# A change to a kernel

A Trainium2 kernel in Tile. Each change is traced through the code before it is run; then its result is given, and at the end why.

## The inputs

From the reference program:

~~~python
D_MODEL = 2048
BATCH = 1
SEQ = 256
DEPTH = 1
D_MIX = D_MODEL
GM_GROUPS = 8
GM_DIM = 128
GM_WIDTH = GM_GROUPS * GM_DIM
CHUNK = 128
NA_HEADS = 16
HEAD_DIM = 64
NA_WIDTH = NA_HEADS * HEAD_DIM
IN_WIDTH = 2 * GM_WIDTH + 3 * NA_WIDTH
GRID_W = 64
NA_ROWS = 8
NA_COLS = 16
N_KEYS = 128
N_EXPERTS = N_KEYS * N_KEYS
PEER_HEADS = 8
PEER_QDIM = 256
PEER_QHALF = PEER_QDIM // 2
PEER_TOPK = 16
PEER_CHUNK = 128
ALPHA = (2.0 * DEPTH) ** 0.25
BETA = (8.0 * DEPTH) ** -0.25
LN_EPS = 1e-5
kernel_name = "hymba_gmlp_natten_peer_deepnorm"
_first_inputs = setup_inputs
_narrow_inputs = setup_inputs
~~~

The reference program's inputs, by name, type and shape:

~~~text
x: float32 [1, 256, 2048]
w_in: float32 [1, 2048, 5120]
b_in: float32 [1, 5120]
v_norm_g: float32 [1, 1024]
v_norm_b: float32 [1, 1024]
w_spatial: float32 [1, 8, 128, 128]
b_spatial: float32 [1, 8, 128]
rpb: float32 [1, 16, 15, 31]
w_out: float32 [1, 2048, 2048]
b_out: float32 [1, 2048]
ln1_g: float32 [1, 2048]
ln1_b: float32 [1, 2048]
peer_wq: float32 [1, 2048, 2048]
peer_subkeys: float32 [1, 8, 2, 128, 128]
peer_u: float32 [1, 16384, 2048]
peer_v: float32 [1, 16384, 2048]
ln2_g: float32 [1, 2048]
ln2_b: float32 [1, 2048]
~~~

## The kernel

This version passes the check below.

~~~python
from contextlib import ExitStack
import numpy as np
import concourse.bass as bass
import concourse.tile as tile
from concourse import mybir
from concourse._compat import with_exitstack
F32 = mybir.dt.float32
F32R = mybir.dt.float32r
I32 = mybir.dt.int32
BF16 = mybir.dt.bfloat16
U32 = mybir.dt.uint32
AF = mybir.ActivationFunctionType
OP = mybir.AluOpType
AX = mybir.AxisListType
P = 128
T = 256
D = 2048
KD = D // P
GRP = 8
NH = 16
HD = 64
PH = 8
TK = 16
NKEY = 128
ALPHA = 2.0 ** 0.25
EPS = 1e-5
LOW = -3.0e38
RAW_BUFS = 5
LOOK = 3
MORE = 4
DENSE = 3
CAP = (49, 28, 28)
FIRST = (0, CAP[0], CAP[0] + CAP[1])
NB = sum(CAP)
VBUFS = 5
NONE = 128.0 * 200
LAST = 3
HEAD = 3
KEPT1 = 2
EARLY = 0
VEC_PER_UNIT = 0.64
class Unit:
    __slots__ = ("mm", "pre", "post", "early", "dest", "src")
    def __init__(self, mm, pre=None, post=None, early=None, dest=None):
        self.mm, self.pre, self.post, self.early, self.dest = mm, pre, post, early, dest
@with_exitstack
def tile_encoder_block(ctx: ExitStack, tc: tile.TileContext, a, out):
    nc = tc.nc
    vec, act, pool, pe = nc.vector, nc.scalar, nc.gpsimd, nc.tensor
    const = ctx.enter_context(tc.tile_pool(name="const", bufs=1))
    xsp = ctx.enter_context(tc.tile_pool(name="xsp", bufs=1))
    rawp = ctx.enter_context(tc.tile_pool(name="rawp", bufs=RAW_BUFS))
    hlp = ctx.enter_context(tc.tile_pool(name="hlp", bufs=LOOK + 1))
    dram = ctx.enter_context(tc.tile_pool(name="dram", bufs=1, space=bass.MemoryType.DRAM))
    psp = ctx.enter_context(tc.tile_pool(name="psp", bufs=1, space=bass.MemoryType.PSUM))
    ctx.enter_context(tc.manual_schedule())
    def bank(i):
        return psp.tile([P, 512], F32, name=f"bank{i}", tag=f"bank{i}")
    def const_tile(shape, name, dt=F32):
        return const.tile(shape, dt, name=name, tag=name)
    def load_const(name, shape, src):
        t = const_tile(shape, name)
        pool.dma_start(t, src)
        return t
    def row_bcast(ap1d, n):
        return bass.AP(tensor=ap1d.tensor, offset=ap1d.offset, ap=[[0, P], [1, n]])
    loads, units = [], []
    fin = {"rest": [], "rest1": []}
    def add_stream(src, us):
        assert len(us) == 2 * src.shape[0]
        for i, u in enumerate(us):
            u.src = (0, len(loads) + i // 2, i % 2)
        for r in range(src.shape[0]):
            loads.append(src[r])
        units.extend(us)
    state = dict(split=0, mm=0, load=0, out=0)
    raws, HL = {}, {}
    vraws = {}
    lanes = {}
    posts = []
    def emit_load():
        r = state["load"]
        if r >= len(loads):
            return
        raws[r] = [rawp.tile([P, 1024], F32, name="raw", tag="raw"), 2]
        if r >= 2:
            nc.sync.dma_start(raws[r][0], loads[r])
        elif r == 1:
            for q, h in ((0, 0), (1, 0), (1, 1), (0, 1)):
                nc.sync.dma_start(raws[q][0][:, h * 512:(h + 1) * 512], loads[q][:, h * 512:(h + 1) * 512])
        state["load"] += 1
    def emit_split():
        n = state["split"]
        if n >= len(units):
            return
        if units[n].early:
            units[n].early()
        kind, r, h = units[n].src
        src = vraws if kind else raws
        raw = src[r][0][:, h * 512:(h + 1) * 512]
        if units[n].dest:
            H, L = units[n].dest()
        else:
            p = hlp
            if more:
                p = more["p"] if more["n"] > LOOK else hlp
                more["n"] = (more["n"] + 1) % (LOOK + 1 + MORE)
            H = p.tile([P, 512], F32R, name="H", tag="H")
            L = p.tile([P, 512], F32R, name="L", tag="L")
        if len(H.shape) == 3:
            raw = raw.rearrange("p (k t) -> p k t", t=T)
        act.activation(H, raw, AF.Copy)
        vec.tensor_tensor(L, raw, H.bitcast(F32), op=OP.subtract)
        HL[n] = (H, L)
        state["split"] += 1
        src[r][1] -= 1
        if src[r][1] == 0:
            del src[r]
            if kind:
                emit_values()
            else:
                emit_load()
    more = {}
    credit = {"v": 0.0}
    def step_lanes():
        credit["v"] = min(credit["v"] + VEC_PER_UNIT, VEC_PER_UNIT)
        for key in list(lanes):
            if key[:2] == "to" and credit["v"] <= -0.6:
                continue
            q = lanes[key]
            while q:
                try:
                    credit["v"] -= next(q[0]) or 0.0
                    break
                except StopIteration:
                    q.pop(0)
            if not q:
                del lanes[key]
    def add_bg(key, gen):
        lanes.setdefault(key, []).append(gen)
    def drain_lanes():
        while lanes:
            step_lanes()
    def flush_posts():
        now = posts[:]
        del posts[:]
        for f in now:
            f()
    def run_units(upto):
        while state["mm"] < upto:
            n = state["mm"]
            ahead = 0
            while state["split"] < len(units):
                u = units[state["split"]]
                if state["split"] > n and ahead == 2 or not u.dest and state["out"] > LOOK + (MORE if more else 0):
                    break
                state["out"] += not u.dest
                ahead += 1
                emit_split()
            u = units[n]
            if u.pre:
                u.pre()
            H, L = HL.pop(n)
            state["out"] -= not u.dest
            if u.mm:
                u.mm(H, L)
            flush_posts()
            if u.post:
                posts.append(u.post)
            state["mm"] += 1
            step_lanes()
    xs = {}
    def new_x():
        xs["X"] = xsp.tile([P, KD, 2, T], F32R, name="xHL", tag="xHL")
        xs["H"], xs["L"] = xs["X"][:, :, 0, :], xs["X"][:, :, 1, :]
    new_x()
    def stationary_units(bank_of, finish):
        st = {}
        us = []
        for j in range(4):
            def pre(j=j):
                if j == 0:
                    st["ps"] = bank_of()
            def mm(H, L, j=j):
                ps = st["ps"]
                for i in range(4):
                    k = 4 * j + i
                    h, l = H[:, i * P:(i + 1) * P], L[:, i * P:(i + 1) * P]
                    pe.matmul(ps, lhsT=h, rhs=xs["X"][:, k].rearrange("p j t -> p (j t)"),
                              start=k == 0, stop=False)
                    pe.matmul(ps[:, T:], lhsT=l, rhs=xs["H"][:, k, :], start=False, stop=k == KD - 1)
            us.append(Unit(mm, pre=pre, post=(lambda: finish(st.pop("ps"))) if j == 3 else None))
        return us
    def moving_unit(sH, sL, dst, first, last, tbs=(0, 1)):
        def mm(H, L):
            for tb in tbs:
                h, l, ps = sH(tb), sL(tb), dst(tb)
                pe.matmul(ps, lhsT=h, rhs=H, start=first, stop=False)
                pe.matmul(ps, lhsT=l, rhs=H, start=False, stop=False)
                pe.matmul(ps, lhsT=h, rhs=L, start=False, stop=last)
        return mm
    pre_stack = ExitStack()
    prem = pre_stack.enter_context(tc.tile_pool(name="prem", bufs=1))
    mixH = prem.tile([P, KD, T], F32R, name="mixH")
    mixL = prem.tile([P, KD, T], F32R, name="mixL")
    res = prem.tile([P, 2, D], F32, name="res")
    q_stack = ExitStack()
    preq = q_stack.enter_context(tc.tile_pool(name="preq", bufs=1))
    qT = preq.tile([P, GRP, T], F32, name="qT")
    kT = preq.tile([P, GRP, T], F32, name="kT")
    val = preq.tile([P, 2, 1024], F32, name="val")
    vg = preq.tile([P, 2, 1024], F32, name="vg")
    uT = preq.tile([P, GRP, T], F32, name="uT")
    wsT = preq.tile([P, GRP, P], F32, name="wsT")
    bsb = preq.tile([P, GRP, P], F32, name="bsb")
    vng = preq.tile([P, 1024], F32, name="vng")
    vnb = preq.tile([P, 1024], F32, name="vnb")
    rr = {"n": 0}
    free_banks = [0, 1, 2, 7]
    def next_bank():
        i = free_banks[rr["n"] % 4]
        rr["n"] += 1
        return bank(i)
    def halves(ps, then):
        t = const.tile([P, T], F32, name="half", tag="w", bufs=3)
        act.activation(t, ps[:, T:], AF.Copy)
        then(ps[:, :T], t)
    def q_finish(b):
        def f(ps):
            def add(p, t):
                vec.scalar_tensor_tensor(t, p, binT[:, b:b + 1], t, op0=OP.add, op1=OP.add)
                vec.tensor_scalar(qT[:, b, :], t, HD ** -0.5, None, op0=OP.mult)
            halves(ps, add)
        return f
    def k_finish(b):
        def f(ps):
            halves(ps, lambda p, t: vec.scalar_tensor_tensor(kT[:, b, :], p, binT[:, 8 + b:9 + b], t,
                                                             op0=OP.add, op1=OP.add))
            if b == 0:
                add_bg("att1", pause(4))
            for h in range(2):
                add_bg("att%d" % h, attention(h, 2 * b + h))
        return f
    def u_finish(b):
        def f(ps):
            halves(ps, lambda p, t: vec.tensor_tensor(uT[:, b, :], p, t, op=OP.add))
            posts.append(lambda: act.activation(uT[:, b, :], uT[:, b, :], AF.Gelu, bias=binT[:, 16 + b:17 + b],
                                                scale=1.0))
        return f
    def moving_units(cg, dest, after):
        st = {}
        us = []
        def fin():
            for tb in range(2):
                vec.tensor_tensor(dest(tb), st[tb], st["b"], op=OP.add)
            if after:
                after()
        for k in range(KD):
            def pre(k=k):
                if k == 0:
                    st[0], st[1] = next_bank(), next_bank()
                    st["b"] = preq.tile([P, 512], F32, name="brow", tag="brow", bufs=1)
                    nc.sync.dma_start(st["b"], row_bcast(a["b_row"][cg], 512))
            us.append(Unit(
                moving_unit(lambda tb, k=k: xs["H"][:, k, tb * P:(tb + 1) * P],
                            lambda tb, k=k: xs["L"][:, k, tb * P:(tb + 1) * P],
                            lambda tb: st[tb], k == 0, k == KD - 1),
                pre=pre, post=fin if k == KD - 1 else None))
        return us
    def ln_scale(st, n):
        mv = const.tile([P, 2], F32, name="mv", tag="mv", bufs=2)
        vec.bn_aggr(mv, st[:, :n, :])
        sd = const.tile([P, 1], F32, name="sd", tag="sd", bufs=2)
        act.activation(sd, mv[:, 1:2], AF.Sqrt, bias=epst, scale=1.0)
        rs = const.tile([P, 1], F32, name="rs", tag="rs", bufs=2)
        vec.reciprocal(rs, sd)
        return mv, rs
    att_stack = ExitStack()
    attp = att_stack.enter_context(tc.tile_pool(name="attp", bufs=2))
    biases = {}
    def load_bias(h):
        if h < NH and h not in biases:
            t = attp.tile([P, 2, T], F32, name="abias", tag="abias", bufs=3)
            nc.sync.dma_start(t, a["bias"][h])
            biases[h] = t
    def attention(lane, h):
        j, o = h // 2, HD * (h % 2)
        sb, tb_ = (3, 4) if lane == 0 else (5, 6)
        load_bias(h)
        bt = biases[h]
        sc = bank(sb)
        for qb in range(2):
            pe.matmul(sc[:, qb * T:(qb + 1) * T], lhsT=qT[o:o + HD, j, qb * P:(qb + 1) * P],
                      rhs=kT[o:o + HD, j, :], start=True, stop=True)
        yield
        s2 = attp.tile([P, 2, T], F32, name="s2", tag="s2")
        mx = attp.tile([P, 2], F32, name="mx", tag="mx")
        sm = attp.tile([P, 2], F32, name="sm", tag="sm")
        for qb in range(2):
            vec.tensor_tensor_reduce(out=s2[:, qb, :], in0=sc[:, qb * T:(qb + 1) * T], in1=bt[:, qb, :],
                                     scale=1.0, scalar=LOW, op0=OP.add, op1=OP.max, accum_out=mx[:, qb:qb + 1])
        nm = attp.tile([P, 2], F32, name="nm", tag="nm")
        vec.tensor_scalar(nm, mx, -1.0, None, op0=OP.mult)
        load_bias(h + 2)
        yield
        for qb in range(2):
            act.activation(s2[:, qb, :], s2[:, qb, :], AF.Exp, bias=nm[:, qb:qb + 1], scale=1.0,
                           accum_out=sm[:, qb:qb + 1])
        yield
        rc = attp.tile([P, 2], F32, name="rc", tag="rc")
        vec.reciprocal(rc, sm)
        for qb in range(2):
            vec.tensor_scalar(s2[:, qb, :], s2[:, qb, :], rc[:, qb:qb + 1], None, op0=OP.mult)
        yield
        tp = bank(tb_)
        for qb in range(2):
            for kb in range(2):
                pe.transpose(tp[:, kb * T + qb * P:kb * T + (qb + 1) * P], s2[:, qb, kb * P:(kb + 1) * P], ident)
        yield
        pT = attp.tile([P, 2, T], F32, name="pT", tag="pT")
        act.activation(pT.rearrange("p k q -> p (k q)"), tp, AF.Copy)
        yield
        pv = bank(tb_)
        for kb in range(2):
            pe.matmul(pv[o:o + HD, :T], lhsT=val[:, kb, h * HD:(h + 1) * HD], rhs=pT[:, kb, :],
                      start=kb == 0, stop=kb == 1)
        yield
        act.activation(mixH[o:o + HD, GRP + j, :], pv[o:o + HD, :T], AF.Copy)
        yield
        vec.tensor_tensor(mixL[o:o + HD, GRP + j, :], pv[o:o + HD, :T],
                          mixH[o:o + HD, GRP + j, :].bitcast(F32), op=OP.subtract)
    def pause(n):
        for _ in range(n):
            yield
    def v_norm():
        for tb in range(2):
            act.activation(vg[:, tb, :], vg[:, tb, :], AF.Gelu)
        yield
        yield
        mr = []
        for tb in range(2):
            st = const.tile([P, 2, 6], F32, name="bst", tag="bst", bufs=2)
            for c in range(2):
                vec.bn_stats(st[:, c, :], vg[:, tb, c * 512:(c + 1) * 512])
                yield
            mr.append(ln_scale(st, 2))
        for tb in range(2):
            mv, rs = mr[tb]
            for c in range(2):
                s = slice(c * 512, (c + 1) * 512)
                vec.scalar_tensor_tensor(vg[:, tb, s], vg[:, tb, s], mv[:, 0:1], vng[:, s],
                                         op0=OP.subtract, op1=OP.mult)
                yield
                vec.scalar_tensor_tensor(vg[:, tb, s], vg[:, tb, s], rs, vnb[:, s], op0=OP.mult, op1=OP.add)
                yield
        yield from pause(12)
        for g in range(GRP):
            yield from spatial(g)
    def spatial(g):
        ps = bank(5 + g % 2)
        for n in range(2):
            pe.matmul(ps[:, n * P:(n + 1) * P], lhsT=vg[:, n, g * P:(g + 1) * P], rhs=wsT[:, g, :],
                      start=True, stop=True)
        yield
        sv = attp.tile([P, 2, P], F32, name="sv", tag="sv")
        vec.tensor_tensor(sv, ps[:, :T].rearrange("p (n q) -> p n q", n=2),
                          bsb[:, None, g, :].to_broadcast([P, 2, P]), op=OP.add)
        mx = attp.tile([P, T], F32, name="mixraw", tag="mixraw")
        vec.tensor_tensor(mx, sv.rearrange("p n q -> p (n q)"), uT[:, g, :], op=OP.mult)
        yield
        act.activation(mixH[:, g, :], mx, AF.Copy)
        yield
        vec.tensor_tensor(mixL[:, g, :], mx, mixH[:, g, :].bitcast(F32), op=OP.subtract)
        yield
    mixps = {}
    def wout_units(dcs, held=0):
        us = []
        for k in range(KD):
            keep = k >= KD - held
            for dc in dcs:
                def pre(k=k, dc=dc):
                    if k == 0:
                        for tb in range(2):
                            mixps[tb, dc] = bank((0, 1, 2, 7, 3, 4, 5, 6)[dc * 2 + tb])
                def mm(H, L, k=k, dc=dc, keep=keep):
                    def part(tbs):
                        moving_unit(lambda tb: mixH[:, k, tb * P:(tb + 1) * P],
                                    lambda tb: mixL[:, k, tb * P:(tb + 1) * P],
                                    lambda tb: mixps[tb, dc], k == 0, k == KD - 1, tbs)(H, L)
                    if keep:
                        part((0,))
                        fin["rest1"].append(lambda: part((1,)))
                    else:
                        part((0, 1))
                us.append(Unit(
                    mm, pre=pre,
                    dest=(lambda k=k: [lnp.tile([P, 512], F32R, name="%s%d" % (q, k)) for q in ("wH", "wL")]) if keep else None,
                    post=(lambda dc=dc: add_bg("mix", mix_done(dc))) if k == KD - 1 and not held else None))
        return us
    def mix_done(dc, tbs=(0, 1)):
        for tb in tbs:
            s = res[:, tb, dc * 512:(dc + 1) * 512]
            vec.tensor_tensor(s, mixps[tb, dc], s, op=OP.add)
            yield
            vec.bn_stats(x1st[tb][:, dc, :], s)
            yield
    x1st = {}
    scores = {}
    top = {}
    got = {}
    seen = {}
    def wq_finish(b):
        def f(ps):
            qs = topp.tile([P, T], F32, name="qs", tag="qs", bufs=2)
            halves(ps, lambda p, t: vec.tensor_tensor(qs, p, t, op=OP.add))
            def later():
                yield
                sp = bank(6)
                for tb in range(2):
                    pe.matmul(sp[:, tb * P:(tb + 1) * P], lhsT=qs[:, tb * P:(tb + 1) * P], rhs=subT[:, b, :],
                              start=True, stop=True)
                yield
                act.activation(scores["s"][:, :, b, :], sp[:, :T].rearrange("p (t n) -> p t n", t=2), AF.Copy)
                if b % 2 == 1:
                    for tb in range(2):
                        add_bg("topk", topk(tb, b // 2))
                yield
            add_bg("score", later())
        return f
    def count_seen(tb, h, c, A, B):
        yield from pause(5)
        for k in range(PH):
            pe.matmul(seen[tb][:, :NKEY], lhsT=A[:, k, :], rhs=B[:, k, :], start=h == 0 and c == 0 and k == 0,
                      stop=h == PH - 1 and c == 1 and k == PH - 1)
        got["seen"] = got.get("seen", 0) + 1
        yield
    def topk(tb, h):
        def tile_(shape, name, dt=F32):
            return topp.tile(shape, dt, name=name, tag="%s%d" % (name, tb), bufs=1)
        tv, ti, tif = tile_([P, 2, TK], "tv"), tile_([P, 2, TK], "ti", U32), tile_([P, 2, TK], "tif")
        for p in range(2):
            s = scores["s"][:, tb, 2 * h + p, :]
            s2 = tile_([P, NKEY], "s2k")
            vec.max(tv[:, p, 0:8], s)
            vec.max_index(ti[:, p, 0:8], tv[:, p, 0:8], s)
            vec.match_replace(out=s2, in_to_replace=tv[:, p, 0:8], in_values=s, imm_value=LOW)
            yield 0.7
            vec.max(tv[:, p, 8:16], s2)
            vec.max_index(ti[:, p, 8:16], tv[:, p, 8:16], s2)
            yield 0.5
        vec.tensor_copy(tif, ti)
        cand, cand2 = tile_([P, TK, TK], "cand"), tile_([P, TK * TK], "cand2")
        vec.tensor_tensor(cand, tv[:, 0, :, None].to_broadcast([P, TK, TK]),
                          tv[:, 1, None, :].to_broadcast([P, TK, TK]), op=OP.add)
        yield 0.45
        cf = cand.rearrange("p a b -> p (a b)")
        best = top["best"][:, tb, h, :]
        pos = tile_([P, TK], "pos", U32)
        vec.max(best[:, 0:8], cf)
        vec.max_index(pos[:, 0:8], best[:, 0:8], cf)
        yield 0.7
        vec.match_replace(out=cand2, in_to_replace=best[:, 0:8], in_values=cf, imm_value=LOW)
        vec.max(best[:, 8:16], cand2)
        yield 0.7
        vec.max_index(pos[:, 8:16], best[:, 8:16], cand2)
        pp = tile_([P, 2, TK], "pp", U32)
        vec.tensor_scalar(pp[:, 0, :], pos, 4, None, op0=OP.logical_shift_right)
        vec.tensor_scalar(pp[:, 1, :], pos, 15, None, op0=OP.bitwise_and)
        pf = tile_([P, 2, TK], "pf")
        vec.tensor_copy(pf, pp)
        yield 0.65
        for p in range(2):
            oh = cand if p == 0 else cand2.rearrange("p (a b) -> p a b", b=TK)
            vec.tensor_tensor(oh, pf[:, p, :, None].to_broadcast([P, TK, TK]),
                              iota[:, None, 0:TK].to_broadcast([P, TK, TK]), op=OP.is_equal)
            vec.tensor_tensor(oh, oh, tif[:, p, None, :].to_broadcast([P, TK, TK]), op=OP.mult)
            yield 0.7
            vec.tensor_reduce(top["i%d" % p][:, tb, h, :], oh, axis=AX.X, op=OP.add)
            yield 0.35
        if tb not in seen:
            seen[tb] = bank((2, 7)[tb])
        for c in range(2):
            s = slice(c * PH, (c + 1) * PH)
            A, B = [topp.tile([P, PH, NKEY], BF16, name="hot%d" % p, tag="hot%d" % p, bufs=4) for p in range(2)]
            for p, o in enumerate((A, B)):
                vec.tensor_tensor(o, iota[:, None, :].to_broadcast([P, PH, NKEY]),
                                  top["i%d" % p][:, tb, h, s, None].to_broadcast([P, PH, NKEY]), op=OP.is_equal)
                yield 1.1
            add_bg("seen", count_seen(tb, h, c, A, B))
            yield
        got[h] = got.get(h, 0) + 1
        if got[h] == 2:
            add_bg("gate", gate_head(h))
    tab = [dram.tile([NKEY * P + 1, 2 * P], F32, name="tab%d" % tb) for tb in range(2)]
    gate, put, hput = {}, {}, {0: [], 1: []}
    def after(i, js):
        for j in js:
            tc.add_manual_dep(i, j.name, mybir.DependencyInfo(mybir.DependencyClass.Sync, mybir.DependencyReason.DATA),
                              reason="the table's order")
    def apart(tb, i):
        tc.declare_no_dep(i, group="tab%d" % tb, reason="places that differ")
        tc.add_to_no_dep_group("tab%d" % tb, i)
        return i
    def zero_table():
        z = preq.tile([P, T], F32, name="zero", tag="zero")
        pool.memset(z, 0.0)
        for tb in range(2):
            nc.sync.dma_start(tab[tb][0:1, :], z[0:1, :])
        for c in range(16):
            for tb in range(2):
                yield from pause(4)
                nc.sync.dma_start(tab[tb][1 + c * 1024:1 + (c + 1) * 1024, 0:P].rearrange("(p r) t -> p r t", r=8),
                                  z[:, None, 0:P].to_broadcast([P, 8, P]))
    def gate_head(h):
        b = top["best"][:, :, h, :]
        e = topp.tile([P, 2, TK], F32, name="ge", tag="ge", bufs=2)
        vec.tensor_tensor(e, b, b[:, :, 0:1].to_broadcast([P, 2, TK]), op=OP.subtract)
        act.activation(e, e, AF.Exp)
        pl = topp.tile([P, 2, TK], F32, name="pl", tag="pl", bufs=2)
        for tb in range(2):
            vec.tensor_scalar(pl[:, tb], top["i0"][:, tb, h, :], float(2 * P), tcol, op0=OP.mult, op1=OP.add)
        vec.scalar_tensor_tensor(gate["i"][:, :, h, :], top["i1"][:, :, h, :], float(2 * P * P), pl, op0=OP.mult, op1=OP.add)
        yield
        sm = topp.tile([P, 2], F32, name="gs", tag="gs", bufs=2)
        vec.tensor_reduce(sm, e, axis=AX.X, op=OP.add)
        vec.reciprocal(sm, sm)
        vec.tensor_tensor(gate["g"][:, :, h, :], e, sm[:, :, None].to_broadcast([P, 2, TK]), op=OP.mult)
        yield
        now = {0: [], 1: []}
        for k in range(TK):
            for tb in range(2):
                i = apart(tb, pool.indirect_dma_start(
                    out=tab[tb].rearrange("e (t o) -> (e t) o", o=1),
                    out_offset=bass.IndirectOffsetOnAxis(ap=gate["i"][:, tb, h, k:k + 1], axis=0),
                    in_=gate["g"][:, tb, h, k:k + 1], in_offset=None, compute_op=OP.add).ins)
                now[tb].append(i)
        for tb in range(2):
            after(now[tb][0], put.get(tb, []))
            put[tb] = now[tb]
        top["done"] = top.get("done", 0) + 1
    def u_finish_block(b):
        def f(ps):
            held = {}
            def add(p, t):
                vec.tensor_tensor(t, p, t, op=OP.add)
                held["t"] = t
            halves(ps, add)
            def gelu():
                s = upp.tile([P, T], F32, name="hs", tag="hs", bufs=3)
                act.activation(s, held["t"], AF.Gelu)
                for tb in range(2):
                    hput[tb].append(apart(tb, nc.scalar.dma_start(tab[tb][1 + b * P:1 + (b + 1) * P, P:],
                                                                  s[:, tb * P:(tb + 1) * P]).ins))
                if b == NKEY - 1:
                    more_tabs()
            posts.append(gelu)
        return f
    lists = {}
    def make_lists():
        f = lp.tile([P, 2, NKEY], F32, name="f")
        for tb in range(2):
            vec.tensor_scalar(f[:, tb, :], seen[tb][:, :NKEY], 0.0, None, op0=OP.is_gt)
        vec.memset(f[:, :, :DENSE], 0.0)
        cls = lp.tile([P, 3, NKEY], BF16, name="cls")
        vec.tensor_tensor(cls[:, 0, :], f[:, 0, :], f[:, 1, :], op=OP.mult)
        for j in range(2):
            vec.tensor_tensor(cls[:, 1 + j, :], f[:, j, :], cls[:, 0, :], op=OP.subtract)
        yield 1.4
        yield
        sums = bank(2)
        for k in range(3):
            pe.matmul(sums[:, k * P:(k + 1) * P], lhsT=cls[:, k, :], rhs=ones, start=True, stop=True)
        yield
        tot = lp.tile([P, 3, P], BF16, name="tot")
        act.activation(tot.rearrange("p k b -> p (k b)"), sums[:, :3 * P], AF.Copy)
        yield
        yield
        place, count = bank(3), bank(7)
        for k in range(3):
            s = slice(k * P, (k + 1) * P)
            pe.matmul(place[:, s], lhsT=less, rhs=cls[:, k, :], start=True, stop=False)
            pe.matmul(place[:, s], lhsT=tot[:, k, :], rhs=less, start=False, stop=True)
        for k in range(3):
            pe.matmul(count[:, 16 * k:16 * k + 16], lhsT=tot[:, k, :], rhs=ones[:, :16], start=True, stop=True)
        yield
        w = [lp.tile([P, NKEY], F32, name="w%d" % k) for k in range(3)]
        for k in range(3):
            vec.scalar_tensor_tensor(w[k], place[:, k * P:(k + 1) * P], 128.0 * FIRST[k] - NONE, cls[:, k, :],
                                     op0=OP.add, op1=OP.mult)
        yield 0.9
        vec.tensor_tensor(w[0], w[0], w[1], op=OP.add)
        vec.scalar_tensor_tensor(w[0], w[0], NONE, w[2], op0=OP.add, op1=OP.add)
        wi, ws = [lp.tile([P, NKEY], I32, name="wi%d" % k) for k in range(2)], w[1:]
        vec.tensor_copy(wi[0], w[0])
        yield 0.7
        vec.tensor_scalar(wi[1], wi[0], 127, None, op0=OP.bitwise_and)
        vec.tensor_copy(ws[1], wi[1])
        vec.tensor_scalar(wi[0], wi[0], 7, None, op0=OP.logical_shift_right)
        vec.tensor_copy(ws[0], wi[0])
        yield 0.8
        over = lp.tile([P, 3], F32, name="over")
        for k in range(3):
            vec.tensor_scalar(over[:, k:k + 1], count[:, 16 * k:16 * k + 1], 128.0 * CAP[k], None, op0=OP.is_gt)
        om = lp.tile([P, 1], F32, name="om")
        vec.tensor_reduce(om, over, axis=AX.X, op=OP.max)
        vec.tensor_copy(lists["over"], om)
        yield 0.6
        col, row = ws
        L = bank(6)
        hot = {}
        def one_hot(b):
            A = lp.tile([P, P], BF16, name="hotA", tag="hotA", bufs=10)
            B = lp.tile([P, 2, NB], BF16, name="hotB", tag="hotB", bufs=10)
            vec.tensor_scalar(A, iota, row[:, b:b + 1], None, op0=OP.is_equal)
            vec.tensor_scalar(B[:, 0, :], iota[:, :NB], col[:, b:b + 1], rank, op0=OP.is_equal, op1=OP.mult)
            vec.tensor_scalar(B[:, 1, :], iota[:, :NB], col[:, b:b + 1], float(b), op0=OP.is_equal, op1=OP.mult)
            hot[b] = A, B
        for i in range(DENSE, NKEY + 8):
            if i < NKEY:
                one_hot(i)
            b = i - 8
            if b >= DENSE:
                A, B = hot.pop(b)
                pe.matmul(L[:, :2 * NB], lhsT=A, rhs=B.rearrange("p j c -> p (j c)"), start=b == DENSE, stop=b == NKEY - 1)
            yield 0.9
        la = lp.tile([P, NB], F32, name="la")
        act.activation(la, L[:, :NB], AF.Copy)
        yield
        lf = lp.tile([P, NB], F32, name="lf")
        vec.scalar_tensor_tensor(lf, L[:, NB:2 * NB], 128.0, la, op0=OP.mult, op1=OP.add)
        vec.tensor_scalar(lf, lf, float(NKEY * P), None, op0=OP.min)
        vec.tensor_copy(lists["tab"], lf)
        vec.tensor_scalar(lists["val"], lf, -1.0, 0.0, op0=OP.add, op1=OP.max)
        lists["ready"] = True
    def order():
        both, one, two = [[(h, FIRST[k] + c) for c in range(CAP[k])] for k, h in enumerate(((0, 1), (0,), (1,)))]
        seq = [((0, 1), -1 - b) for b in range(DENSE)]
        one = [x for y in zip(one, two) for x in y]
        m = len(both) - LAST
        for i in range(m):
            seq.append(both[i])
            seq += one[len(one) * i // m:len(one) * (i + 1) // m]
        return seq + both[m:]
    SEQ = order()
    vst = dict(load=0, tab=0, w=0)
    tabs, W, yps = {}, {}, {}
    def column(n, which):
        c = SEQ[n][1]
        return bass.IndirectOffsetOnAxis(ap=lists[which][:, c:c + 1], axis=0)
    def emit_values():
        n = vst["load"]
        if n >= len(SEQ):
            return
        vst["load"] += 1
        t = vp.tile([P, D], F32, name="vraw", tag="vraw", bufs=VBUFS)
        vraws[n] = [t, 4]
        b = -1 - SEQ[n][1]
        if b >= 0:
            nc.sync.dma_start(t, a["pv"][b * P:(b + 1) * P, :])
        else:
            pool.indirect_dma_start(out=t, out_offset=None, in_=a["pv"], in_offset=column(n, "val"))
    def emit_tab():
        n = vst["tab"]
        vst["tab"] += 1
        t = tabs[n] = vp.tile([P, 2, 2 * P], F32, name="tb", tag="tb", bufs=4)
        b = -1 - SEQ[n][1]
        for tb in SEQ[n][0]:
            if b >= 0:
                after(nc.sync.dma_start(t[:, tb, :], tab[tb][1 + b * P:1 + (b + 1) * P, :]).ins, put[tb] + [hput[tb][b]])
            else:
                assert len(hput[tb]) == NKEY
                i = pool.indirect_dma_start(out=t[:, tb, :], out_offset=None, in_=tab[tb], in_offset=column(n, "tab")).ins
                if n == DENSE:
                    after(i, put[tb] + hput[tb])
    def more_tabs():
        while vst["tab"] < min(vst["w"] + 3, len(SEQ)) and (SEQ[vst["tab"]][1] < 0 or len(hput[1]) == NKEY):
            emit_tab()
    def w_steps(n):
        hs = SEQ[n][0]
        s = slice(hs[0], hs[-1] + 1)
        def product():
            t = tabs[n]
            vec.tensor_tensor(t[:, s, P:], t[:, s, :P], t[:, s, P:], op=OP.mult)
        def high():
            W[n] = vp.tile([P, 2, 2, P], F32R, name="w", tag="wv", bufs=4)
            act.activation(W[n][:, 0, s, :], tabs[n][:, s, P:], AF.Copy)
        def low():
            vec.tensor_tensor(W[n][:, 1, s, :], tabs.pop(n)[:, s, P:], W[n][:, 0, s, :].bitcast(F32), op=OP.subtract)
            vst["w"] = n + 1
            more_tabs()
        return product, high, low
    def v_units():
        us = []
        places = [(n, dc) for n in range(len(SEQ) - LAST) for dc in range(4)]
        places += [(n, dc) for dc in range(4) for n in range(len(SEQ) - LAST, len(SEQ))]
        seen = set()
        todo = [[] for _ in places]
        def kept(i):
            if i < RAW_BUFS:
                t = rawp.tile([P, 1024], F32R, name="raw", tag="raw")
                return t[:, :512], t[:, 512:]
            return [endp.tile([P, 512], F32R, name="%s%d" % (q, i)) for q in "HL"]
        for n, dc in places:
            hs = SEQ[n][0]
            def pre(n=n, dc=dc):
                if n == 0:
                    for tb in range(2):
                        yps[tb, dc] = bank((4, 5, 6, 7, 2, 3, 0, 1)[dc * 2 + tb])
            def mm(H, L, n=n, dc=dc, hs=hs):
                def part(tb):
                    w = W[n]
                    moving_unit(lambda tb: w[:, 0, tb, :], lambda tb: w[:, 1, tb, :],
                                lambda tb: yps[tb, dc], n == 0, n == len(SEQ) - 1, (tb,))(H, L)
                part(hs[0])
                if n >= len(SEQ) - LAST:
                    fin["rest"].append((n, dc, lambda: part(1)))
                elif hs == (0, 1):
                    part(1)
            u = Unit(mm, pre=pre, dest=(lambda i=len(us) - len(places) + 4 * LAST: kept(i)) if n >= len(SEQ) - LAST else None,
                     post=(lambda dc=dc: fin["y"](dc)) if n == len(SEQ) - 1 else None)
            u.src = (1, n, dc)
            if n not in seen:
                seen.add(n)
                for back, f in zip((3, 1, 0), w_steps(n)):
                    todo[max(len(us) - back, 0)].append(f)
            us.append(u)
        for u, fs in zip(us, todo):
            u.early = (lambda fs=fs: [f() for f in fs]) if fs else None
        return us
    def interleave(blocks):
        us = [u for js in zip(*blocks[:HEAD]) for u in js]
        return us + [u for b in blocks[HEAD:] for u in b]
    def x_units(j):
        r = []
        for i in range(2):
            s = slice(4 * j + 2 * i, 4 * j + 2 * i + 2)
            r.append(Unit(None, dest=lambda s=s: [xs[q][:, s, :] for q in "HL"]))
        return r
    us = []
    for cg in range(2):
        us += moving_units(cg, lambda tb, cg=cg: vg[:, tb, cg * 512:(cg + 1) * 512],
                           (lambda: add_bg("vnorm", v_norm())) if cg == 1 else None)
    for j in range(4):
        add_stream(a["xT"][j:j + 1], x_units(j))
        add_stream(a["wv"][2 * j:2 * j + 2], us[4 * j:4 * j + 4])
    units[1:4] = [units[2], units[3], units[1]]
    add_stream(a["wv"][8:], us[16:])
    add_stream(a["wu"], [u for b in range(8) for u in stationary_units(next_bank, u_finish(b))])
    add_stream(a["wval"], [u for cg in range(2)
                           for u in moving_units(2 + cg, lambda tb, cg=cg: val[:, tb, cg * 512:(cg + 1) * 512], None)])
    add_stream(a["wqk"], [u for b in range(8) for fin in (q_finish(b), k_finish(b))
                          for u in stationary_units(next_bank, fin)])
    n_in = len(units)
    add_stream(a["wout01"], wout_units([0, 1]))
    for dc in (2, 3):
        add_stream(a["wout%d" % dc], wout_units([dc], KEPT1 if dc == 3 else 0))
    n_w1 = len(units)
    us = interleave([stationary_units(lambda b=b: bank((4, 3, 5)[b % 3]), wq_finish(b)) for b in range(16)])
    for i, u in enumerate(us[:EARLY]):
        u.dest = lambda i=i: [lnp.tile([P, 512], F32R, name="%s%d" % (q, i)) for q in ("qH", "qL")]
    add_stream(a["wq"], us)
    n_wq = len(units)
    add_stream(a["ut"], [u for b in range(NKEY) for u in stationary_units(lambda b=b: bank((0, 1, 4)[b % 3]), u_finish_block(b))])
    n_u = len(units)
    units.extend(v_units())
    n_v = len(units)
    for _ in range(RAW_BUFS):
        emit_load()
    ident = const_tile([P, P], "ident")
    iota = const_tile([P, P], "iota", BF16)
    dif = preq.tile([P, P], I32, name="dif", tag="dif")
    pool.iota(dif, pattern=[[1, P]], base=0, channel_multiplier=-1)
    pool.iota(iota, pattern=[[1, P]], base=0, channel_multiplier=0, allow_small_or_imprecise_dtypes=True)
    vec.tensor_scalar(ident, dif, 0.0, None, op0=OP.is_equal)
    less, ones = const_tile([P, P], "less", BF16), const_tile([P, P], "ones", BF16)
    vec.tensor_scalar(less, dif, 0.0, None, op0=OP.is_gt)
    vec.memset(ones, 1.0)
    tcol, rank = const_tile([P, 1], "tcol"), const_tile([P, 1], "rank")
    pool.iota(tcol, pattern=[[1, 1]], base=2 * P, channel_multiplier=1, allow_small_or_imprecise_dtypes=True)
    pool.iota(rank, pattern=[[1, 1]], base=1, channel_multiplier=1, allow_small_or_imprecise_dtypes=True)
    epst = const_tile([P, 1], "epst")
    vec.memset(epst, EPS)
    binT = load_const("binT", [P, 24], a["b_inT"])
    g1T = load_const("g1T", [P, KD], a["ln1_gT"])
    b1T = load_const("b1T", [P, KD], a["ln1_bT"])
    def prepare():
        yield from pause(10)
        nc.sync.dma_start(vng, row_bcast(a["vn_g"], 1024))
        yield from pause(6)
        nc.sync.dma_start(vnb, row_bcast(a["vn_b"], 1024))
        yield from pause(6)
        nc.sync.dma_start(wsT, a["w_sT"])
        yield from pause(6)
        nc.sync.dma_start(bsb.rearrange("p g q -> p (g q)"), row_bcast(a["b_s"], GRP * P))
        yield from pause(12)
        for tb in range(2):
            nc.sync.dma_start(res[:, tb, :], a["x"][tb * P:(tb + 1) * P, :])
            yield from pause(6)
        for h in range(2):
            load_bias(h)
        for c in range(4):
            s = slice(c * 512, (c + 1) * 512)
            br = preq.tile([P, 512], F32, name="brow2", tag="brow2", bufs=1)
            nc.sync.dma_start(br, row_bcast(a["b_out"][s], 512))
            yield from pause(5)
            for tb in range(2):
                vec.scalar_tensor_tensor(res[:, tb, s], res[:, tb, s], ALPHA, br, op0=OP.mult, op1=OP.add)
                yield
    add_bg("prep", prepare())
    add_bg("zero", zero_table())
    run_units(n_in)
    for tb in range(2):
        x1st[tb] = const.tile([P, 4, 6], F32, name="x1st%d" % tb, tag="x1st%d" % tb)
    run_units(n_in + 16)
    drain_lanes()
    att_stack.close()
    q_stack.close()
    lnp_stack = ExitStack()
    lnp = lnp_stack.enter_context(tc.tile_pool(name="lnp", bufs=1))
    run_units(n_w1 - 4)
    warm = const.tile([P, 1], F32, name="warm", tag="warm")
    act.activation(warm, epst, AF.Sqrt)
    run_units(n_w1)
    flush_posts()
    drain_lanes()
    new_x()
    x1d = dram.tile([P, 2, D], F32, name="x1d")
    for _ in mix_done(3, (0,)):
        pass
    mr = {0: ln_scale(x1st[0], 4)}
    nm = const.tile([P, 1], F32, name="nm1", tag="nm1")
    vec.scalar_tensor_tensor(nm, mr[0][0][:, 0:1], -1.0, mr[0][1], op0=OP.mult, op1=OP.mult)
    for c in range(4):
        s = slice(c * 512, (c + 1) * 512)
        act.activation(res[:, 0, s], res[:, 0, s], AF.Identity, bias=nm, scale=mr[0][1])
    for f in fin["rest1"]:
        f()
    for _ in mix_done(3, (1,)):
        pass
    mr[1] = ln_scale(x1st[1], 4)
    def ln1_norm(c):
        s = slice(c * 512, (c + 1) * 512)
        vec.tensor_scalar(res[:, 1, s], res[:, 1, s], mr[1][0][:, 0:1], mr[1][1], op0=OP.subtract, op1=OP.mult)
    def ln1_split(c):
        x1 = lnp.tile([P, 4, T], F32, name="x1", tag="x1", bufs=2)
        for h in range(2):
            ps = bank((0, 1, 2, 7)[(2 * c + h) % 4])
            for i in range(2):
                k = 4 * c + 2 * h + i
                for tb in range(2):
                    pe.transpose(ps[:, i * T + tb * P:i * T + (tb + 1) * P], res[:, tb, k * P:(k + 1) * P], ident)
            for i in range(2):
                k = 4 * c + 2 * h + i
                if i:
                    vec.tensor_scalar(x1[:, 2 * h + i, :], ps[:, i * T:(i + 1) * T], g1T[:, k:k + 1], b1T[:, k:k + 1],
                                      op0=OP.mult, op1=OP.add)
                else:
                    act.activation(x1[:, 2 * h + i, :], ps[:, i * T:(i + 1) * T], AF.Identity, bias=b1T[:, k:k + 1],
                                   scale=g1T[:, k:k + 1])
        for h in range(2):
            s, d = slice(2 * h, 2 * h + 2), slice(4 * c + 2 * h, 4 * c + 2 * h + 2)
            act.activation(xs["H"][:, d, :], x1[:, s, :], AF.Copy)
            vec.tensor_tensor(xs["L"][:, d, :], x1[:, s, :], xs["H"][:, d, :].bitcast(F32), op=OP.subtract)
    ln1_norm(0)
    for c in range(4):
        if c < 3:
            ln1_norm(c + 1)
        ln1_split(c)
        if c:
            run_units(n_w1 + HEAD * c)
    pool.dma_start(x1d, res)
    lnp_stack.close()
    pre_stack.close()
    up_stack = ExitStack()
    upp = up_stack.enter_context(tc.tile_pool(name="upp", bufs=1))
    more.update(p=up_stack.enter_context(tc.tile_pool(name="more", bufs=MORE)), n=0)
    gate["g"] = upp.tile([P, 2, PH, TK], F32, name="gate_g")
    gate["i"] = upp.tile([P, 2, PH, TK], U32, name="gate_i")
    for n, dt in (("tab", U32), ("val", U32)):
        lists[n] = upp.tile([P, NB], dt, name="list_" + n)
    lists["over"] = upp.tile([P, 1], I32, name="list_over")
    top_stack = ExitStack()
    topp = top_stack.enter_context(tc.tile_pool(name="topp", bufs=1))
    scores["s"] = topp.tile([P, 2, 16, NKEY], F32, name="scores")
    subT = topp.tile([P, 16, NKEY], F32, name="subT")
    pool.dma_start(subT, a["subT"])
    for n in ("best", "i0", "i1"):
        top[n] = topp.tile([P, 2, PH, TK], F32, name="top_" + n)
    run_units(n_wq)
    while top.get("done", 0) < PH or got.get("seen", 0) < 4 * PH:
        run_units(state["mm"] + 1)
    top_stack.close()
    vp_stack = ExitStack()
    vp = vp_stack.enter_context(tc.tile_pool(name="vp", bufs=1))
    lp_stack = ExitStack()
    lp = lp_stack.enter_context(tc.tile_pool(name="lp", bufs=1))
    add_bg("tolist", make_lists())
    while not lists.get("ready"):
        run_units(state["mm"] + 1)
    lp_stack.close()
    for _ in range(VBUFS):
        emit_values()
    more_tabs()
    run_units(n_u)
    y_st = {tb: const.tile([P, 4, 6], F32, name="yst%d" % tb, tag="x1st%d" % tb) for tb in range(2)}
    ys = {}
    def y_done(dc, tb):
        s = slice(dc * 512, (dc + 1) * 512)
        vec.scalar_tensor_tensor(ys["y"][:, tb, s], x1b[:, tb, s], ALPHA, yps[tb, dc], op0=OP.mult, op1=OP.add)
        yield
        vec.bn_stats(y_st[tb][:, dc, :], ys["y"][:, tb, s])
        yield
    def ln2(tb, spread):
        y, g2r, b2r = ys["y"], ys["g"], ys["b"]
        mv, rs = ln_scale(y_st[tb], 4)
        yield
        nm = const.tile([P, 1], F32, name="nm2", tag="nm2", bufs=2)
        vec.scalar_tensor_tensor(nm, mv[:, 0:1], -1.0, rs, op0=OP.mult, op1=OP.mult)
        for c in range(4):
            s = slice(c * 512, (c + 1) * 512)
            yc = y[:, tb, s]
            if c < spread:
                act.activation(yc, yc, AF.Identity, bias=nm, scale=rs)
                pool.tensor_tensor(yc, yc, g2r[:, s], op=OP.mult)
                pool.tensor_tensor(yc, yc, b2r[:, s], op=OP.add)
            else:
                vec.scalar_tensor_tensor(yc, yc, mv[:, 0:1], g2r[:, s], op0=OP.subtract, op1=OP.mult)
                vec.scalar_tensor_tensor(yc, yc, rs, b2r[:, s], op0=OP.mult, op1=OP.add)
            (nc.scalar if c % 2 else nc.sync).dma_start(out[tb * P:(tb + 1) * P, s], yc)
            yield
    def residual():
        yield from pause(24)
        for c in range(4):
            s = slice(c * 512, (c + 1) * 512)
            for j, n in enumerate(("ln1_g", "ln1_b")):
                pool.dma_start(gb1[:, j, s], row_bcast(a[n][s], 512))
                yield from pause(5)
            for tb in range(2):
                pool.dma_start(x1b[:, tb, s], x1d[:, tb, s])
                yield from pause(5)
        for tb in range(2):
            for c in range(4):
                s = slice(c * 512, (c + 1) * 512)
                for j, op in enumerate((OP.mult, OP.add)):
                    yield from pause(11)
                    vec.tensor_tensor(x1b[:, tb, s], x1b[:, tb, s], gb1[:, j, s], op=op)
        ys["y"] = gb1
        for c in range(4):
            s = slice(c * 512, (c + 1) * 512)
            for q in "gb":
                pool.dma_start(ys[q][:, s], row_bcast(a["ln2_" + q][s], 512))
                yield from pause(5)
    def y_ready(dc):
        add_bg("y", y_done(dc, 0))
    fin["y"] = y_ready
    run_units(n_u + 4 * DENSE)
    end_stack = ExitStack()
    endp = end_stack.enter_context(tc.tile_pool(name="endp", bufs=1))
    ends = xsp.tile([P, 2, 2, D], F32, name="yx", tag="xHL")
    gb1, x1b = ends[:, 0], ends[:, 1]
    ys["g"], ys["b"] = [endp.tile([P, D], F32, name=n) for n in ("g2r", "b2r")]
    add_bg("residual", residual())
    run_units(n_v - 4)
    act.activation(warm, epst, AF.Sqrt)
    run_units(n_v)
    flush_posts()
    add_bg("y", ln2(0, 2))
    rest = sorted(fin["rest"], key=lambda x: (x[1], x[0]))
    for i, (n, dc, f) in enumerate(rest):
        f()
        step_lanes()
        if i % LAST == LAST - 1 and dc < 3:
            add_bg("y", y_done(dc, 1))
    drain_lanes()
    for _ in y_done(3, 1):
        pass
    for _ in ln2(1, 1):
        pass
    flag = nc.values_load(lists["over"][0:1, 0:1], min_val=0, max_val=1)
    with tc.If(flag > 0):
        y = ys["y"]
        vec.memset(y, 0.0)
        with tc.For_i(0, NKEY, 1) as i:
            t = vp.tile([P, D], F32, name="vraw", tag="vraw", bufs=VBUFS)
            nc.sync.dma_start(t, a["pv"].rearrange("(b p) d -> b p d", p=P)[bass.ds(i, 1)].rearrange("a p d -> p (a d)"))
            g = vp.tile([P, 2, 2 * P], F32, name="tb", tag="tb", bufs=4)
            for tb in range(2):
                nc.sync.dma_start(g[:, tb, :], tab[tb][1:, :].rearrange("(b p) w -> b p w", p=P)[bass.ds(i, 1)]
                                  .rearrange("a p w -> p (a w)"))
            w = vp.tile([P, 2, 2, P], F32R, name="w", tag="wv", bufs=4)
            vec.tensor_tensor(g[:, :, P:], g[:, :, :P], g[:, :, P:], op=OP.mult)
            act.activation(w[:, 0, :, :], g[:, :, P:], AF.Copy)
            vec.tensor_tensor(w[:, 1, :, :], g[:, :, P:], w[:, 0, :, :].bitcast(F32), op=OP.subtract)
            for dc in range(4):
                s = slice(dc * 512, (dc + 1) * 512)
                H = hlp.tile([P, 512], F32R, name="H", tag="H")
                L = hlp.tile([P, 512], F32R, name="L", tag="L")
                act.activation(H, t[:, s], AF.Copy)
                vec.tensor_tensor(L, t[:, s], H.bitcast(F32), op=OP.subtract)
                for tb in range(2):
                    ps = bank(dc * 2 + tb)
                    moving_unit(lambda tb: w[:, 0, tb, :], lambda tb: w[:, 1, tb, :], lambda tb: ps, True, True, (tb,))(H, L)
                    vec.tensor_tensor(y[:, tb, s], y[:, tb, s], ps, op=OP.add)
        for tb in range(2):
            for dc in range(4):
                s = slice(dc * 512, (dc + 1) * 512)
                vec.scalar_tensor_tensor(y[:, tb, s], x1b[:, tb, s], ALPHA, y[:, tb, s], op0=OP.mult, op1=OP.add)
                vec.bn_stats(y_st[tb][:, dc, :], y[:, tb, s])
            for _ in ln2(tb, 0):
                pass
    end_stack.close()
    vp_stack.close()
    up_stack.close()
def _layout(i):
    f = np.ascontiguousarray
    x = i["x"].reshape(T, D)
    w_in, b_in = i["w_in"][0], i["b_in"][0]
    r = {}
    r["x"] = f(x)
    r["xT"] = f(x.T.reshape(4, 4, P, T).transpose(0, 2, 1, 3)).reshape(4, P, 1024)
    def stream(u):
        return f(u.reshape(-1, 2, P, 512).transpose(0, 2, 1, 3)).reshape(-1, P, 1024)
    def blocks(w, interleaved=False):
        n = w.shape[1] // P
        u = w.reshape(4, 4, P, n, P).transpose(3, 0, 2, 1, 4).reshape(n, 4, P, 512)
        if interleaved:
            head = u[:HEAD].transpose(1, 0, 2, 3).reshape(-1, P, 512)
            u = np.concatenate([head, u[HEAD:].reshape(-1, P, 512)])
        return stream(u)
    def columns(w):
        return w.reshape(KD, P, -1, 512).transpose(2, 0, 1, 3)
    qk = w_in[:, 2048:4096].reshape(D, 2, GRP, P).transpose(0, 2, 1, 3).reshape(D, 2048)
    r["wqk"] = blocks(qk)
    r["wval"] = stream(columns(w_in[:, 4096:5120]))
    r["wv"] = stream(columns(w_in[:, 1024:2048]))
    r["wu"] = blocks(w_in[:, :1024])
    r["b_inT"] = f(np.concatenate([b_in[2048:4096], b_in[:1024]]).reshape(24, P).T)
    r["b_row"] = f(np.concatenate([b_in[1024:2048], b_in[4096:5120]]).reshape(4, 512))
    r["vn_g"], r["vn_b"] = f(i["v_norm_g"][0]), f(i["v_norm_b"][0])
    r["w_sT"] = f(i["w_spatial"][0].transpose(2, 0, 1))
    r["b_s"] = f(i["b_spatial"][0].reshape(GRP * P))
    t = np.arange(T)
    row, col = t // 64, t % 64
    cs = np.clip(col - 8, 0, 48)
    ro = row[None, :] - row[:, None] + 7
    co = col[None, :] - col[:, None] + 15
    inside = (col[None, :] >= cs[:, None]) & (col[None, :] < cs[:, None] + 16)
    bias = i["rpb"][0][:, ro, np.clip(co, 0, 30)]
    bias[:, ~inside] = -1.0e30
    r["bias"] = f(bias.reshape(NH, 2, P, T).transpose(0, 2, 1, 3))
    wo = i["w_out"][0].reshape(KD, P, 4, 512).transpose(0, 2, 1, 3)
    r["wout01"], r["wout2"], r["wout3"] = stream(wo[:, :2]), stream(wo[:, 2]), stream(wo[:, 3])
    r["b_out"] = f(i["b_out"][0])
    r["ln1_g"], r["ln1_b"] = f(i["ln1_g"][0]), f(i["ln1_b"][0])
    r["ln1_gT"], r["ln1_bT"] = f(i["ln1_g"][0].reshape(KD, P).T), f(i["ln1_b"][0].reshape(KD, P).T)
    r["ln2_g"], r["ln2_b"] = f(i["ln2_g"][0]), f(i["ln2_b"][0])
    r["wq"] = blocks(i["peer_wq"][0], True)
    r["subT"] = f(i["peer_subkeys"][0].reshape(16, NKEY, P).transpose(2, 0, 1))
    u = i["peer_u"][0].reshape(P, NKEY, 2, 8, P).transpose(1, 2, 4, 3, 0)
    r["ut"] = f(u).reshape(2 * NKEY, P, 1024)
    r["pv"] = f(i["peer_v"][0].reshape(P, NKEY, D).transpose(1, 0, 2)).reshape(NKEY * P, D)
    return r
def kernel(**inputs):
    import concourse.bacc as bacc
    from concourse.bass_utils import run_bass_kernel_spmd
    arrays = _layout({k: np.asarray(v) for k, v in inputs.items()})
    nc = bacc.Bacc("TRN2", target_bir_lowering=False, num_devices=1)
    a = {n: nc.dram_tensor("in_" + n, v.shape, mybir.dt.from_np(v.dtype), kind="ExternalInput").ap()
         for n, v in arrays.items()}
    out = nc.dram_tensor("out_y", (T, D), F32, kind="ExternalOutput").ap()
    with tile.TileContext(nc) as tc:
        tile_encoder_block(tc, a, out)
    r = run_bass_kernel_spmd(nc, [{"in_" + n: v for n, v in arrays.items()}], core_ids=[0])
    return r.results[0]["out_y"].reshape(1, T, D)
~~~

## The check

Each version is built for the chip and then run in the instruction-level simulator with its race detector on. The run must end, and the outputs must be finite and agree with the reference within bounds. A version can fail by a data race, a semaphore race, a deadlock, NaN or inf, wrong values, a read of memory that it has not written, or a refusal by the build. The simulator fills memory that was never written with NaN and refuses most reads of bytes that still belong to an earlier tile. Tile gives a tile its slot at its first write; tiles of one tag take their slots in the order in which the code first writes them, while other ready work may be reordered; a deadlock over slots is found when the kernel is built.

## Change 1, to the kernel above

~~~diff
--- before.py
+++ after.py
@@ -414,7 +414,7 @@
             qs = topp.tile([P, T], F32, name="qs", tag="qs", bufs=2)
             halves(ps, lambda p, t: vec.tensor_tensor(qs, p, t, op=OP.add))
             def later():
-                yield
+                yield from pause(4)
                 sp = bank(6)
                 for tb in range(2):
                     pe.matmul(sp[:, tb * P:(tb + 1) * P], lhsT=qs[:, tb * P:(tb + 1) * P], rhs=subT[:, b, :],
@@ -566,7 +566,7 @@
         for j in range(2):
             vec.tensor_tensor(cls[:, 1 + j, :], f[:, j, :], cls[:, 0, :], op=OP.subtract)
         yield 1.4
-        yield
+        yield from pause(5)
         sums = bank(2)
         for k in range(3):
             pe.matmul(sums[:, k * P:(k + 1) * P], lhsT=cls[:, k, :], rhs=ones, start=True, stop=True)
@@ -898,8 +898,11 @@
     while not lists.get("ready"):
         run_units(state["mm"] + 1)
     lp_stack.close()
-    for _ in range(VBUFS):
-        emit_values()
+    def first_values():
+        for _ in range(VBUFS):
+            emit_values()
+            yield from pause(7)
+    add_bg("values", first_values())
     more_tabs()
     run_units(n_u)
     y_st = {tb: const.tile([P, 4, 6], F32, name="yst%d" % tb, tag="x1st%d" % tb) for tb in range(2)}
~~~

### Trace

1. The hunks, in order.
 - Hunk 1, `later()` in `wq_finish`: one `yield` becomes four before the matmul that reads `qs` (topp, tag `qs`, `bufs=2`) and writes bank 6.
 - Hunk 2, `make_lists`: one `yield` becomes five before `sums = bank(2)`, which reads `cls`.
 - Hunk 3: the five initial `emit_values()` calls move into a generator on lane `values`, seven steps apart; tag `vraw`, `VBUFS` = 5, and `vraws[0..4]`.

2. Lane speed for hunk 1. `step_lanes` runs once per unit and advances the `score` lane's first generator by one yield. All `later()` generators share lane `score`, so they run one after another. Before: pause, matmul, activation, that is 3 steps, with the StopIteration merging into the next generator's first step. Now: four pauses, matmul, activation, that is 6 steps. `stationary_units` makes 4 units per block, so a block finishes every 4 units. The question is whether the lane now falls behind production while `qs` has two slots.

3. First trips, counting units from `n_w1`. `interleave` places blocks 0 to 2 in units 0..11, so their last units are 9, 10, 11. A post is flushed in the following unit, before its `step_lanes`. Thus qs0, qs1, qs2 are written in units 10, 11, 12, and for b ≥ 2 qs b is written in unit 4b+4. Generator 0 takes its first step at unit 10.
 - Before: matmul 0 at unit 11, matmul 1 at 14, matmul 2 at 17. qs2 (unit 12) follows matmul 0, qs3 (unit 16) follows matmul 1, qs4 (unit 20) follows matmul 2. Every reuse follows its reader.
 - Now: matmul 0 at 14, matmul 1 at 20, matmul b at 14+6b.

4. Reuse now. qs(b+2) takes the slot of qs b and is written in unit 4b+12; the reader of qs b is emitted in unit 6b+14. The write comes 2+2b units ahead of the reader it must wait for. For b=0: qs2 at unit 12, reader at 14. For b=3: qs5 at 24, reader at 32. For b=13, the last pair: qs15 at 64, reader at 92.

5. Is an early write alone fatal? At b=0 VectorE stops at `vec.tensor_tensor(qs, p, t, op=OP.add)` until PE runs matmul 0. In PE order the matmuls of units 13 and 14 come first and need their L tiles. Once `more` is set, the split loop goes up to 8 outstanding pairs. At unit 8 the splits reach 11; at 9, 13; at 10, 15; at 11, 17; at 12, 19. So L13 and L14 precede the blocked write, and on engine order alone this trip could get through.

6. At b=3 that slack is gone. At unit 24 the outstanding limit (`state["out"] > LOOK + MORE`, that is above 7) allows eight pairs, units 24..31. L32 is split in unit 25, after the flush that issues qs5's write on VectorE. `run_units` calls `u.mm(H, L)` before `step_lanes()`, so PE has unit 32's matmuls ahead of matmul 3. The circle:
 - qs5's write on VectorE waits for qs3's release, hence for matmul 3.
 - matmul 3 sits on PE behind unit 32's `lhsT=l` matmul.
 - that matmul waits for L32, a VectorE `subtract` queued behind qs5's write.
 
 `tc.manual_schedule()` is entered at the top, so the written order is the one to count on. VectorE is a strict FIFO, and PE's matmuls keep program order as the Trainium skill states for TensorE, only weight loads being pulled ahead. Nothing breaks the circle. Larger b only widens the distance: b=4 writes in unit 28 and reads in 38.

7. Could the `half` tile or bank 6 excuse the wait? `half` has 3 buffers and its reader is the blocked add itself. Bank 6 is written and evacuated inside one generator. Neither removes qs's dependence on its slot.

8. Hunk 2: `cls` stays in `lp` until `lists["ready"]`, and bank 2's `seen` was read by the first `tensor_scalar` before the pause. The delay only postpones `sums`.

9. Hunk 3: the five calls span about 28 steps, with `list(lanes)` visiting `values` every unit. DENSE tiles come first and need no lists; the rest use lists already ready. `v_units` splits begin only after the 512 `ut` units. `make_lists` spends some 130 paced steps plus stalls before that point, so the remaining count is not formed exactly, but several tens of units are needed and the 512 leave a wide margin. Slots number five for five tiles.

10. Weighing: hunks 2 and 3 show no fault. Hunk 1 makes the score lane slower (6 steps) than production (4 units) with two `qs` slots, and closes a VectorE–PE cycle by qs5 at the latest. The slot wait is sound, so no stale data is read; the instructions should simply never proceed, and the build should find it as a slot deadlock.

Verdict before the run: it deadlocks (chance of passing: 4 in 100).

### Result

The version deadlocked.

~~~text
DeadlockException: Deadlock detected!
Tile qs_4146 (needed by I-4149, InstTensorTensor from kernel.py::415) is waiting for a slot of tag 'qs' (without tag= or offset=, a tile's tag is its name) of pool 'topp' (bufs=2); all of that tag's slots are held by qs_4019, qs_4076.
Tile raw_4172 (needed by I-4173, InstDMACopy from kernel.py::87) is waiting for a slot of tag 'raw' (without tag= or offset=, a tile's tag is its name) of pool 'rawp' (bufs=5); all of that tag's slots are held by raw_4008, raw_4039, raw_4065, raw_4100, raw_4135.
Tile bank5_4279 (needed by I-4280, InstMatmult from kernel.py::189) is waiting for a slot of tag 'bank5' (without tag= or offset=, a tile's tag is its name) of pool 'psp' (bufs=1); all of that tag's slots are held by bank5_4067.
Tile H_4297 (needed by I-4299, InstActivation from kernel.py::112) is waiting for a slot of tag 'H' (without tag= or offset=, a tile's tag is its name) of pool 'more' (bufs=4); all of that tag's slots are held by H_4154, H_4168, H_4189, H_4205.
If the tiles on a line above must be live at the same time, raise bufs= for their tag or give some of them another tag.
  line 1074, in kernel: with tile.TileContext(nc) as tc:
~~~

## Trying a fix

Step 6 found it: `qs_4146` is likely qs5, with qs3 and qs4 in `qs_4019` and `qs_4076`; `bank5_4279` then stops block 8 in unit 32 ahead of matmul 3. Hunk 1's pause needs deeper `qs` buffering, which leaves bank 6's single lane intact.

~~~diff
--- before.py
+++ after.py
@@ -412,5 +412,5 @@
     def wq_finish(b):
         def f(ps):
-            qs = topp.tile([P, T], F32, name="qs", tag="qs", bufs=2)
+            qs = topp.tile([P, T], F32, name="qs", tag="qs", bufs=8)
             halves(ps, lambda p, t: vec.tensor_tensor(qs, p, t, op=OP.add))
             def later():
~~~

With eight slots, qs(b+8) is written in unit 4b+36 and its predecessor read in unit 6b+14; at the last pair, b=7, that is 64 against 56, so every reader comes first. Six more tiles cost 6 KiB per partition in `topp`, roughly 153 KiB in all, below the end phase's roughly 195. Lists should be ready near unit 524 and the five value loads by 553, before splits near 568. A miscount there is the remaining risk. Chance of passing: 91 in 100.

The patched version passed the check.

The run confirms that eight `qs` slots remove the deadlock with all three hunks kept; no hunk was tested alone, and the patched version was not run on a chip. The patch cures the fault: it adds no order and gives up 6 KiB per partition, no overlap. By the count, seven slots would do (qs15 at 64, reader of qs8 at 62; not run). The lane in `add_bg("score", later())` is another place where a mend could be tried.

## Why change 1 failed

The rule: a write to a reused slot waits for the last reader of the tile in it, so that reader must not stand, on its own engine, behind work that waits for this write or for an instruction queued behind it. It comes from Tile's slots, with each engine's instructions kept in written order.

Before the change, `later()` took three lane steps against four units per block, so one lane kept up and `bufs=2` sufficed: each matmul was emitted before its slot was written again.

On a chip. The build stops while the instructions are being ordered, so no program exists and nothing reaches a chip.

The trace in hindsight. Steps 4 to 6 decided it, and their numbers hold on a recount: six steps against four units, two slots, and qs5's write in unit 24 against the reader of qs3, whose slot it takes, in unit 32. Step 6 closed the circle through L32; the trace did not weigh the stationary units' own bank. By the message, bank 5 closes a second circle: unit 32 likely opens block 8 on the bank that block 5 holds until the blocked add reads it. Step 9 left the `make_lists` count unformed and called the margin wide without counting `topk`, whose sixteen paced generators (about 11.4 of credit each, against 0.64 per unit) also use up many of the 512 units. The patched version keeps hunks 2 and 3 and passes, which settles both doubts for the check.

To carry over. When a pause is added to a generator that shares one lane with its siblings, compare its steps per instance with the units per instance produced, then check whether the slot of any tile it reads is rewritten so far ahead that the reader falls, on its own engine, behind work that waits for the blocked write or for an instruction queued behind it.
